# A change to a kernel

A Trainium2 kernel in raw Bass. Each change is traced through the code before it is run; then its result is given, and at the end why.

## The inputs

From the reference program:

~~~python
D_MODEL = 1024
BATCH = 1
SEQ = 512
DEPTH = 1
N_META = 16
EPS = 1e-6
DA_HEADS = 4
DA_HEAD_DIM = 64
DA_V_DIM = 2 * DA_HEAD_DIM
DA_WIDTH = DA_HEADS * DA_V_DIM
ROPE_THETA = 500000.0
ROPE_DIM = DA_HEAD_DIM // 4
Q_BLOCK = 128
GLA_HEADS = 4
GLA_DK = 64
GLA_DV = 128
GLA_WIDTH = GLA_HEADS * GLA_DV
GLA_GATE_RANK = 16
GLA_TAU = 16.0
GLA_CHUNK = 64
MIX_WIDTH = DA_WIDTH + GLA_WIDTH
IN_SIZES = (DA_HEADS * 2 * DA_HEAD_DIM, DA_HEADS * 2 * DA_HEAD_DIM, DA_WIDTH, GLA_HEADS * GLA_DK, GLA_HEADS * GLA_DK, GLA_WIDTH, GLA_WIDTH, GLA_GATE_RANK, GLA_GATE_RANK)
IN_WIDTH = sum(IN_SIZES)
PEER_HEADS = 8
PEER_NKEYS = 128
PEER_EXPERTS = PEER_NKEYS * PEER_NKEYS
PEER_KEY_DIM = 128
PEER_TOPK = 16
PEER_BLOCK = 256
POOL_WINDOWS = (2, 4, 8, 16)
N_POOL_GROUPS = 4
D_POOL = D_MODEL // 2
POOL_GROUP = D_POOL // N_POOL_GROUPS
N_HEADS = 8
D_LAT = D_MODEL // 8
N_IDX_HEADS = 8
D_IDX = 32
INDEX_SCALE = (N_IDX_HEADS ** -0.5) * (D_IDX ** -0.5)
ATTN_SCALE = D_LAT ** -0.5
def setup_inputs(seed=0):
    out = dict(first_inputs(seed))
    for name, value in second_inputs(seed + 1).items():
        if name != "x":
            out[name + "_2"] = value
    return out
def setup_inputs(seed=0):
    import zlib
    import numpy as np
    out = dict(_drawn_inputs(seed))
    spreads = {}
    factors = {'gla_norm_w': 2.697, 'b_gate_2': 8.0, 'kv_norm_g_2': 3.579}
    for name, (base, spread) in spreads.items():
        noise = np.random.default_rng([zlib.crc32(name.encode()), seed]).standard_normal(out[name].shape)
        drawn = base * np.exp(spread * noise) if base else spread * noise
        out[name] = jnp.asarray(drawn.astype(out[name].dtype))
    for name, factor in factors.items():
        out[name] = (out[name] * factor).astype(out[name].dtype)
    return out
~~~

## The kernel

This version passes the check below. Parts that the changes do not touch are left out, as marked.

~~~python
import collections
import itertools
import math
from contextlib import ExitStack
import numpy as np
import concourse.bass as bass
from concourse import mybir
F32 = mybir.dt.float32
F32R = mybir.dt.float32r
BF16 = mybir.dt.bfloat16
U32 = mybir.dt.uint32
ALU = mybir.AluOpType
ACT = mybir.ActivationFunctionType
AX = mybir.AxisListType
P = 128
# ... lines 16 to 18 left out
NT = T // P
META = 16
TM = META + T
# ... lines 22 to 29 left out
DA_HEADS, DA_DIM, DA_V = 4, 64, 128
# ... lines 31 to 36 left out
CONSTS = {}
def _const_layout():
    at = 0
    for name, width in (("ident", P), ("causal", P), ("causal_fill", P), ("iota", P), ("sum_f", P + 2),
# ... lines 41 to 47 left out
def const_table():
# ... lines 49 to 57 left out
    put("ident", np.eye(P, dtype=np.float32))
# ... lines 59 to 79 left out
class Chain:
# ... lines 81 to 90 left out
    def end_loop(self, turns):
        assert self.n - self.start == self.per_turn, (self.n - self.start, self.per_turn)
        self.n = self.start + self.per_turn * turns
        self.turn = None
SEMAPHORES = []
class Scope:
# ... lines 97 to 100 left out
    def sem(self, name):
        sem = self.nc.alloc_semaphore(f"{self.name}_{name}")
# ... lines 103 to 106 left out
class WeightRing:
# ... lines 108 to 125 left out
    def round_hi(self, act, n, slot, turn, width=BANK, rows=SLAB):
        act.wait_ge(self.landed[slot], (turn + 1) * 16)
        act.wait_ge(self.slot_free, n + 1)
        act.activation(self.hi[:, slot, :rows, :width], self.raw[:, slot, :rows, :width], ACT.Copy)\
# ... lines 130 to 146 left out
class Gemm:
    def __init__(self, s, ring, bank, name="", banks=NBANK):
        self.ring, self.bank, self.banks = ring, bank, banks
        self.tile_done, self.bank_free = s.sem(name + "tile_done"), s.sem(name + "bank_free")
        self.slab0, self.tile0 = ring.next, 0
    def plan(self, blocks, turns=1):
# ... lines 153 to 162 left out
        if turns > 1:
# ... lines 164 to 167 left out
        self.slab0 += turns * per[0]
        self.tile0 += turns * per[1]
# ... lines 170 to 223 left out
    def take(self, eng, b, use, turn=0):
# ... lines 225 to 254 left out
    def on_vector(self, dve, chain, use, front=None):
# ... lines 256 to 270 left out
class NormColumns:
    def __init__(self, s, rows, meta, gain_col, hi, lo, ident, bank, xs=None, junk=None,
# ... lines 273 to 276 left out
        self.meta, self.gain, self.hi, self.lo, self.ident, self.bank = meta, gain_col, hi, lo, ident, bank
# ... lines 278 to 286 left out
    def on_scalar(self, act, ready, between=None, after_1=None):
# ... lines 288 to 292 left out
        for k in range(KD):
            act.wait_ge(self.turned, k + 1)
            act.activation(self.hi[:, k, self.cols], self.bank[:, (k + self.turn) % NBANK, :], ACT.Copy,
# ... lines 296 to 328 left out
    def on_tensor(self, pe):
        def turn_token(t, k):
            last = pe.transpose(self.bank[:, (k + self.turn) % NBANK, t * P:(t + 1) * P],
                                self.xs[:, t, k * P:(k + 1) * P], self.ident)
            if t == NT - 1:
                last.then_inc(self.turned, 1)
        def turn_meta(b):
            for k in range(KD):
                last = pe.transpose(self.bank[:, b, k * META:(k + 1) * META],
                                    self.xs[0:META, NT, k * P:(k + 1) * P], self.ident[0:META, 0:META])
# ... lines 339 to 354 left out
def phase_project_1(nc, bank, const, io, life):
    with ExitStack() as ctx:
# ... lines 357 to 377 left out
        S = {n: s.sem(n) for n in names}
        lam_in, lam_prod, lam_sum, lam = (L[n] for n in ("lam_in", "lam_prod", "lam_sum", "lam"))
        ident = const[:, CONSTS["ident"][0]:CONSTS["ident"][1]]
        with ExitStack() as first:
            f = Scope(nc, first, "pn")
            h, junk = f.sb("h", [P, NT + 1, D]), f.sb("junk", [P, D])
            norm = NormColumns(f, h[:, 0:NT, :], h[0:META, NT, :], gain, xh, xl, ident, bank, xs=h, junk=junk,
# ... lines 385 to 452 left out
        def _(act):
# ... lines 454 to 472 left out
            for g in range(4):
                act.wait_ge(S["b_done"], g + 1)
                at_end = CHUNK - 1 if g < 2 else 0
                act.activation(ends[:, g, :], bank[:, SIDE + 1 + g % 2, :]
                               .rearrange("p (c i) -> p c i", i=CHUNK)[:, :, at_end], ACT.Copy)
# ... lines 478 to 488 left out
            for g in range(4):
                act.wait_ge(S["k_turned"], g + 1)
                act.activation(ksT[:, g, :, :].rearrange("p t c -> p (t c)"), bank[:, SIDE + 1 + g % 2, :], ACT.Copy)\
                    .then_inc(S["k_taken"], 1)
            act.wait_ge(S["k_turned"], 5)
            act.activation(kmT[:, :], bank[0:META, SIDE + 1, 0:GK], ACT.Copy).then_inc(S["k_taken"], 1)
            act.wait_ge(S["decayed"], 1)
            for i in range(4):
                round_to(v_b["slab0"] + i + 2)
                if i == 0:
                    act.wait_ge(S["kv_done"], 1)
                    for m in range(2):
                        last = act.activation(st[:, m, 0, :], bank[:, SIDE, m * GLA_DV:(m + 1) * GLA_DV], ACT.Copy,
                                              scale=decay_m[:, m:m + 1])
                    last.then_inc(S["kv_taken"], 1)
                for n in (2 * i, 2 * i + 1):
                    d, cp, half = chunk_units[n]
                    act.wait_ge(S["kv_done"], n + 2)
                    for j in range(2):
                        for m in range(2):
# ... lines 509 to 512 left out
                            last = act.activation(st[:, g, to, :],
                                                  bank[:, SIDE + (n + 1) % 3, (j * 2 + m) * GLA_DV:(j * 2 + m + 1) * GLA_DV],
                                                  ACT.Copy, scale=decay[:, g, ch:ch + 1])
# ... lines 516 to 522 left out
        def _(pe):
# ... lines 524 to 560 left out
            for g in range(4):
# ... lines 562 to 564 left out
                for t in range(NT):
                    last = pe.transpose(bank[:, SIDE + 1 + g % 2, t * P:(t + 1) * P], ks[:, g, t * P:(t + 1) * P], ident)
# ... lines 567 to 569 left out
            for m in range(2):
                last = pe.transpose(bank[0:META, SIDE + 1, m * P:(m + 1) * P], km[:, m, :], ident)
# ... lines 572 to 746 left out
            dve.sem_inc(S["states"], 1)
            def take_output(u):
                t, hp = u // 2, u % 2
                dve.wait_ge(S["o_done"], u + 1)
                out = L["mix_g"][:, t, :].rearrange("p (m hp v) -> p m hp v", m=2, hp=2)[:, :, hp, :]
                dve.tensor_copy(out, bank[:, SIDE + u % 3, 0:2 * GLA_DV].rearrange("p (m v) -> p m v", m=2))\
                    .then_inc(S["o_taken"], 1)
            for u in range(4):
                take_output(u)
            take(gr_b)
            dve.wait_ge(S["lam_landed"], 16 * 4)
            dve.wait_ge(S["norm_w_landed"], 16)
            for n in range(2):
                chain(dve.tensor_tensor(lam_prod[:, n, :], lam_in[:, 2 * n, :], lam_in[:, 2 * n + 1, :], ALU.mult))
            dve.tensor_reduce(lam_sum[:, :], lam_prod[:, :, :], AX.X, ALU.add).then_inc(S["lam_done"], 1)
            for u in range(4, 8):
                take_output(u)
            dve.wait_ge(S["lam_exp"], 1)
            chain(dve.tensor_tensor(lam[:, 0:1], lam[:, 1:2], lam[:, 0:1], ALU.subtract))
            chain(dve.tensor_scalar(lam[:, 0:1], lam[:, 0:1], -LAM_INIT, None, ALU.add))
def first_slab(i):
    return (i + KD // 2 // SLAB) % (KD // SLAB)
def phase_diff_attention(nc, bank, const, io, life):
    with ExitStack() as ctx:
        s = Scope(nc, ctx, "da")
        q, k, km, v, vm, mix, mix_g, gr = (life[n] for n in ("q", "k", "k_m", "v", "v_m", "mix", "mix_g", "gr"))
        qT = s.sb("qT", [P, DA_HEADS, T])
        kT = s.sb("kT", [P, DA_HEADS, TM])
        norm_w, sq, lam = life["norm_w"], s.sb("sq", [P, NT * GLA_HEADS, GLA_DV]), life["lam"]
        ss, root = s.sb("ss", [P, NT * GLA_HEADS]), s.sb("root", [P, NT * GLA_HEADS])
        p = s.sb("p", [P, 2, 2, TM])
        a = s.sb("a", [P, 2, TM])
        aT = s.sb("aT", [P, 2, T])
        aTm = s.sb("aTm", [META, 2, P])
        nmax, total, inv = s.sb("nmax", [P, 4]), s.sb("total", [P, 4]), s.sb("inv", [P, 4])
        q_ready, k_ready = s.sem("q_ready"), s.sem("k_ready")
        squared, mean, rooted = s.sem("squared"), s.sem("mean"), s.sem("rooted")
        q_turned, k_turned = s.sem("q_turned"), s.sem("k_turned")
        scored, maxed, exped, pair_done = s.sem("scored"), s.sem("maxed"), s.sem("exped"), s.sem("pair_done")
        diffed, a_turned, aT_ready = s.sem("diffed"), s.sem("a_turned"), s.sem("aT_ready")
        o_done, o_taken = s.sem("o_done"), s.sem("o_taken")
        vec, own_squared = s.sem("vector_steps"), s.sem("own_squared")
        ident = const[:, CONSTS["ident"][0]:CONSTS["ident"][1]]
        turns = [(hd, t) for hd in range(DA_HEADS) for t in range(NT)]
        def pair(r, c):
            return 2 * c
        def scores_of(r, c):
            return bank[:, pair(r, c):pair(r, c) + 2, :].rearrange("p b n -> p (b n)")[:, 0:TM]
        O_BANK, M_BANK, W_BANK = 4, 5, 6
        LINEAR_FROM = 4
        block = s.block()
        ring, out_ss = life["ring"], life["out_ss"]
        @block.sync
        def _(sp):
            for n in range(SLOTS):
                ring.load(sp, n, n, weight_slab(io["w_out"], first_slab(n), 0))
        @block.gpsimd
        def _(pool):
            ring.open_raw(pool)
            for n in range(SLOTS - 1):
                ring.take_lo(pool, n, n)
        @block.scalar
        def _(act):
            for hd in range(DA_HEADS):
                act.wait_ge(q_turned, hd + 1)
                act.activation(qT[:, hd, :], bank[:, hd, :], ACT.Copy, scale=DA_DIM ** -0.5).then_inc(q_ready, 1)
            act.activation(sq[:, :, :].rearrange("p (t h) v -> p t h v", t=NT),
                           mix_g[:, :, :].rearrange("p t (h v) -> p t h v", h=GLA_HEADS), ACT.Square)\
                .then_inc(squared, 1)
            for r in range(len(turns) + 5):
                if r >= 5:
                    hd, t = turns[r - 5]
                    act.wait_ge(o_taken, r - 4)
                    act.activation(sq[:, 0, :], mix[:, t, hd * DA_V:(hd + 1) * DA_V], ACT.Square,
                                   accum_out=out_ss[:, t * DA_HEADS + hd:t * DA_HEADS + hd + 1]).then_inc(own_squared, 1)
                    act.wait_ge(own_squared, r - 4)
                if 6 <= r < 6 + SLOTS - 1:
                    ring.round_hi(act, r - 6, r - 6, 0)
                if 3 <= r < len(turns) + 3:
                    e = r - 3
                    act.wait_ge(a_turned, e + 1)
                    if e >= 2:
                        act.wait_ge(o_done, e - 1)
                    act.activation(aTm[:, e % 2, :], bank[0:META, M_BANK, 0:P], ACT.Copy)
                    act.activation(aT[:, e % 2, :], bank[:, W_BANK + e % 2, :], ACT.Copy).then_inc(aT_ready, 1)
                if r == 1:
                    act.wait_ge(mean, 1)
                    act.activation(root[:, :], ss[:, :], ACT.Sqrt).then_inc(rooted, 1)
                if r < len(turns):
                    for c in range(2):
                        u = 2 * r + c
                        act.wait_ge(maxed, u + 1)
                        if r >= 2:
                            act.wait_ge(diffed, r - 1)
                        act.activation(p[:, r % 2, c, :], scores_of(r, c), ACT.Exp,
                                       bias=nmax[:, u % 4:u % 4 + 1], accum_out=total[:, u % 4:u % 4 + 1])\
                            .then_inc(exped, 1)
        @block.tensor
        def _(pe):
            def columns(b, hd, src, turned):
                for t in range(NT):
                    last = pe.transpose(bank[:, b, t * P:(t + 1) * P], src[:, t, hd * P:(hd + 1) * P], ident)
                last.then_inc(turned, 1)
            ring.open_slots(pe)
            for hd in range(DA_HEADS):
                columns(hd, hd, q, q_turned)
                columns(DA_HEADS + hd, hd, k, k_turned)
            pe.wait_ge(q_ready, 1)
            for hd in range(DA_HEADS):
                last = pe.transpose(bank[:, 0, hd * META:(hd + 1) * META], km[:, hd * P:(hd + 1) * P],
                                    ident[0:META, 0:META])
            last.then_inc(k_turned, 1)
            pe.wait_ge(q_ready, DA_HEADS)
            pe.wait_ge(k_ready, DA_HEADS + 1)
            def score(r, c):
                hd, t = turns[r]
                u = 2 * r + c
                if r:
                    pe.wait_ge(exped, u - 1)
                cc = slice(c * DA_DIM, (c + 1) * DA_DIM)
                b = pair(r, c)
                pe.matmul(bank[:, b, :], qT[cc, hd, t * P:(t + 1) * P], kT[cc, hd, 0:BANK],
                          start=True, stop=True)
                pe.matmul(bank[:, b + 1, 0:TM - BANK], qT[cc, hd, t * P:(t + 1) * P],
# ... lines 871 to 882 stand in the diff
                if e:
                    pe.wait_ge(o_taken, e)
                o = bank[:, O_BANK, 0:DA_V]
                pe.matmul(o, aTm[:, e % 2, :], vm[:, hd * DA_V:(hd + 1) * DA_V], start=True, stop=False)
                for kt in range(NT):
                    last = pe.matmul(o, aT[:, e % 2, kt * P:(kt + 1) * P],
                                     v[:, kt, hd * DA_V:(hd + 1) * DA_V], start=False, stop=kt == NT - 1)
                last.then_inc(o_done, 1)
# ... lines 891 to 902 stand in the diff
            for hd in range(DA_HEADS):
                dve.wait_ge(k_turned, hd + 1)
                dve.tensor_copy(kT[:, hd, META:TM], bank[:, DA_HEADS + hd, :]).then_inc(k_ready, 1)
            dve.wait_ge(k_turned, DA_HEADS + 1)
            dve.tensor_copy(kT[:, :, 0:META],
                            bank[:, 0, 0:DA_HEADS * META].rearrange("p (h m) -> p h m", m=META))\
                .then_inc(k_ready, 1)
            def norm_sums():
                dve.wait_ge(squared, 1)
                chain(dve.tensor_reduce(ss[:, :], sq[:, :, :], AX.X, ALU.add))
                dve.tensor_scalar(ss[:, :], ss[:, :], 1.0 / GLA_DV, EPS, ALU.mult, ALU.add).then_inc(mean, 1)
            def weigh_linear(r):
                n, t = r, r // GLA_HEADS
                o = mix_g[:, t, r % GLA_HEADS * GLA_DV:(r % GLA_HEADS + 1) * GLA_DV]
                last = dve.scalar_tensor_tensor(o, o, root[:, n:n + 1], norm_w[:, :], ALU.mult, ALU.mult)
                if r % GLA_HEADS == GLA_HEADS - 1:
                    chain(last)
                    dve.tensor_tensor(mix_g[:, t, :], mix_g[:, t, :], gr[:, t, :], ALU.mult)
            def take_output(e):
                hd, t = turns[e]
                dve.wait_ge(o_done, e + 1)
                dve.tensor_copy(mix[:, t, hd * DA_V:(hd + 1) * DA_V], bank[:, O_BANK, 0:DA_V])\
                    .then_inc(o_taken, 1)
            def maximum(r, c):
                u = 2 * r + c
                dve.wait_ge(scored, u + 1)
                if u >= 4:
                    dve.wait_ge(exped, u - 3)
                dve.tensor_reduce(nmax[:, u % 4:u % 4 + 1], scores_of(r, c), AX.X, ALU.max, negate=True)\
                    .then_inc(maxed, 1)
            for r in range(len(turns) + 4):
                if r >= 4:
                    take_output(r - 4)
                if r < len(turns):
                    maximum(r, 0)
                if 1 <= r <= len(turns):
                    e = r - 1
                    o = 2 * (e % 2)
                    dve.wait_ge(exped, 2 * e + 2)
                    if e >= 2:
                        dve.wait_ge(a_turned, e - 1)
                    chain(dve.reciprocal(inv[:, o:o + 2], total[:, o:o + 2]))
                    dve.tensor_scalar(a[:, e % 2, :], p[:, e % 2, 0, :], inv[:, o:o + 1], None, ALU.mult)
                    chain(dve.tensor_tensor(inv[:, o + 1:o + 2], inv[:, o + 1:o + 2], lam[:, 0:1], ALU.mult))
                    dve.scalar_tensor_tensor(a[:, e % 2, :], p[:, e % 2, 1, :], inv[:, o + 1:o + 2],
                                             a[:, e % 2, :], ALU.mult, ALU.add).then_inc(diffed, 1)
                if r < len(turns):
                    maximum(r, 1)
                if r == 0:
                    norm_sums()
                if r == LINEAR_FROM:
                    dve.wait_ge(rooted, 1)
                    chain(dve.reciprocal(root[:, :], root[:, :]))
                if LINEAR_FROM <= r:
                    weigh_linear(r - LINEAR_FROM)
class TurnColumns:
    def __init__(self, s, source, hi, lo, ident, bank, name="t_"):
        self.source, self.hi, self.lo, self.ident, self.bank = source, hi, lo, ident, bank
        self.turned, self.hi_done, self.done = s.sem(name + "turned"), s.sem(name + "hi"), s.sem(name + "done")
    def on_tensor(self, pe, ks):
        for k in ks:
            for t in range(NT):
                last = pe.transpose(self.bank[:, 4 + k % 4, t * P:(t + 1) * P], self.source(k, t), self.ident)
            last.then_inc(self.turned, 1)
    def on_scalar(self, act, ks):
        for k in ks:
            act.wait_ge(self.turned, k + 1)
            act.activation(self.hi[:, k, :], self.bank[:, 4 + k % 4, :], ACT.Copy).then_inc(self.hi_done, 1)
    def on_vector(self, dve, ks):
        for k in ks:
            dve.wait_ge(self.hi_done, k + 1)
            dve.tensor_tensor(self.lo[:, k, :], self.bank[:, 4 + k % 4, :], self.hi[:, k, :].bitcast(F32), ALU.subtract)\
                .then_inc(self.done, 1)
PEER_H, PEER_KEYS, PEER_K = 8, 128, 16
HP = 2 * PEER_H
def phase_mix_out(nc, bank, const, io, life):
    dead = list(SEMAPHORES)
    SEMAPHORES.clear()
    SEMAPHORES.extend(life["ring_sems"])
    with ExitStack() as ctx:
# ... lines 983 to 994 left out
        ident = const[:, CONSTS["ident"][0]:CONSTS["ident"][1]]
# ... lines 996 to 1000 left out
        turn = TurnColumns(s, source, xh, xl, ident, bank)
# ... lines 1002 to 1083 left out
def place(nc, name, at, shape, dt=F32):
    with ExitStack() as over:
        if at:
            over.enter_context(nc.sbuf_tensor(f"below_{name}", [P, at], F32))
        return over.enter_context(nc.sbuf_tensor(name, shape, dt))
Programs = collections.namedtuple("Programs", "sync gpsimd scalar tensor vector ahead")
def phase_peer(nc, bank, const, io, life):
    with ExitStack() as ctx:
        s = Scope(nc, ctx, "pe")
        h = life["h"]
        K, B = PEER_K, HP // 4
# ... lines 1095 to 1105 left out
        ident = const[:, CONSTS["ident"][0]:CONSTS["ident"][1]]
# ... lines 1107 to 1119 left out
        with ExitStack() as first:
# ... lines 1121 to 1135 left out
            norm = NormColumns(f, h, None, gain, xh, xl, ident, bank, gain_landed=gain_landed, turn=A_BANK)
# ... lines 1137 to 1149 left out
        S = {n: s.sem(n) for n in names}
# ... lines 1151 to 1291 left out
        def on_scalar(act, ahead):
            def split_hi(i):
# ... lines 1294 to 1296 left out
                act.activation(wh[:, i % RING, :], raw[:, i % RAW, :], ACT.Copy).then_inc(S["w_hi"], 1)
            def take_item(i):
                kind, n = stream[i]
                act.wait_ge(S["item_done"], i + 1)
                if kind == "query":
                    if n >= 2:
                        act.wait_ge(S["scored"], n - 1)
                    act.activation(qT[:, n % 2, :], bank[:, A_BANK + i % 2, :], ACT.Copy).then_inc(S["taken"], 1)
# ... lines 1305 to 1308 left out
            def take_scores(n):
# ... lines 1310 to 1313 left out
                act.activation(sc[:, b % 2, :, :].rearrange("p (t i) k -> p t i k", i=4)[:, :, i, :],
                               bank[:, S_BANK + n % 2, :].rearrange("p (t k) -> p t k", t=NT), ACT.Copy)\
# ... lines 1316 to 1319 left out
            def take_spread(g):
# ... lines 1321 to 1324 left out
                act.activation(slices[:, piece % 2, :, n:n + SPREAD].rearrange("p i n -> p n i"),
                               bank[:, G_BANK + g % 4, :].rearrange("p (n i) -> p n i", n=SPREAD), ACT.Copy)\
                    .then_inc(S["spread_taken"], 1)
            def split_hidden(n):
# ... lines 1329 to 1333 left out
                act.activation(hh[:, n % 4, :], a_in[:, n % 4, :], ACT.Copy).then_inc(S["h_hi"], 1)
# ... lines 1335 to 1351 left out
        def on_tensor(pe):
# ... lines 1353 to 1374 left out
            def turn_picks():
                pe.wait_ge(S["picked"], B)
                pe.wait_ge(S["hot_used"], B)
                for j in range(3):
                    last = pe.transpose(bank[:, G_BANK + j, 0:P], pick[:, NT - 1, j, :], ident)
# ... lines 1380 to 1414 left out
        def on_vector(dve, ahead, own, weigh):
# ... lines 1416 to 1447 left out
            def number_lanes():
                dve.tensor_tensor(cell_f[:, 0, :], ident, iota, ALU.mult)
# ... lines 1450 to 1617 left out
        self.banks, self.before = {}, {}
# ... lines 1619 to 1647 left out
def phase_second(nc, bank, io, life):
    with ExitStack() as ctx:
# ... lines 1650 to 1656 left out
        B = 2 * X
# ... lines 1658 to 1670 left out
        score = over("score", B + 18688, [P, NT, TM])
# ... lines 1672 to 1713 left out
        S = {n: s.sem(n) for n in names}
        w_landed = [s.sem(f"w_landed{k}") for k in range(RAW)]
        taken_by = {"act": S["act_taken"], "dve": S["dve_taken"]}
        ident = const[:, CONSTS["ident"][0]:CONSTS["ident"][1]]
# ... lines 1718 to 1723 left out
        norm_2 = NormColumns(Scope(nc, ctx, "s2b"), h, None, gain_2, fh, fl, ident, bank, xs_2, junk_2,
# ... lines 1725 to 1733 left out
        I_BANK, C_BANK, M_BANK = 4, 6, 7
        SC_BANK, T_BANK, O_BANK, PM_BANK = 4, 6, 7, 3
# ... lines 1736 to 1843 left out
        def split_hi(act, i):
# ... lines 1845 to 1847 left out
            act.activation(wh[:, i % RING, 0:width(i)], raw[:, i % RAW, 0:width(i)], ACT.Copy)\
# ... lines 1849 to 1852 left out
        def on_scalar(act):
            def take(i):
# ... lines 1855 to 1867 left out
                elif kind == "weigh":
                    act.activation(wiT[:, :], got[0:IDX_H, :], ACT.Copy).then_inc(S["act_taken"], 1)
                else:
# ... lines 1871 to 1875 left out
                    if len(banks) == 2:
                        act.activation(dst[:, 0:HM], got[:, 0:HM], ACT.Copy)
                        act.activation(dst[:, HM:TM], bank[:, banks[1], 0:HM], ACT.Copy).then_inc(S["act_taken"], 1)
                    else:
                        act.activation(dst, got, ACT.Copy).then_inc(S["act_taken"], 1)
# ... lines 1881 to 1888 left out
            def attend(n):
                if n >= 4:
# ... lines 1891 to 1893 left out
                    act.activation(oh[:, hd, t * P:(t + 1) * P], bank[:, O_BANK, 0:P], ACT.Copy)\
                        .then_inc(S["o_hi"], 1)
                if 3 <= n <= NP + 2:
# ... lines 1897 to 1901 left out
                    act.activation(pTm[:, e % 2, :], bank[0:META, PM_BANK, 0:P], ACT.Copy)
                    act.activation(pT[:, e % 2, 0:(t + 1) * P], bank[:, T_BANK, 0:(t + 1) * P], ACT.Copy)\
# ... lines 1904 to 1939 left out
            for k in range(2):
                for t in range(2):
                    act.activation(xs[:, t, halves[k]], xg[:, t, halves[k]], ACT.Copy, scale=rstd[:, 1, t:t + 1])\
                        .then_inc(S["scaled_a"], 1)
            for k in range(KD):
                act.wait_ge(S["x_turned"], k + 1)
                act.activation(xh[:, k, tokens], bank[:, k, :], ACT.Copy, scale=gain[:, k:k + 1]).then_inc(S["x_hi"], 1)
            act.wait_ge(S["small_landed"], 16 * 5)
            for i in range(N):
# ... lines 1949 to 1963 left out
                if i == at["q", 4]:
                    act.wait_ge(S["c_back"], 1)
                    act.activation(cT[:, META:TM], bank[:, C_BANK, :], ACT.Copy)
                    act.activation(cT[:, 0:META], bank[:, M_BANK, 0:META], ACT.Copy).then_inc(S["c_ready"], 1)
                if i == MIX_AT:
                    act.wait_ge(S["summed"], len(units))
                    for g in range(POOL_GROUPS):
                        act.wait_ge(S["mixed"], g + 1)
                        act.activation(ph[:, g, :], bank[:, 4 + g, :], ACT.Copy, scale=scale[:, g:g + 1])\
                            .then_inc(S["mixed_hi"], 1)
                if i == at["yb", 0]:
                    act.wait_ge(S["conv_done"], 1)
                    act.wait_ge(S["o_lo"], NP)
                    act.activation(vh[:, :, :], conv, ACT.Copy).then_inc(S["conv_hi"], 1)
                if kind == "yc":
                    for d in (2 * n, 2 * n + 1):
                        act.wait_ge(S["summed_c"], d + 1)
                        act.activation(mh[:, d, :], m_sum[:, d, :], ACT.Copy).then_inc(S["m_hi"], 1)
# ... lines 1982 to 1984 left out
                if kind == "up":
                    act.wait_ge(S["hidden"], n + 1)
                    act.activation(ah[:, n, :], hid[:, n % 2, :], ACT.Copy).then_inc(S["a_hi"], 1)
            last_stats.on_scalar(act, lambda e, t: e.wait_ge(S["h_done"], NT + t + 1))
        def on_tensor(pe):
# ... lines 1990 to 2074 left out
            def attend(n):
# ... lines 2076 to 2092 left out
                if 2 <= n <= NP + 1:
# ... lines 2094 to 2098 left out
                    pe.transpose(bank[0:META, PM_BANK, 0:P], p[:, e % 3, 0:META], ident)
                    for kt in range(t + 1):
                        last = pe.transpose(bank[:, T_BANK, kt * P:(kt + 1) * P],
                                            p[:, e % 3, META + kt * P:META + (kt + 1) * P], ident)
# ... lines 2103 to 2115 left out
            def turn_half(e):
                pe.wait_ge(S["scaled_a"], 2 * (e + 1))
                pe.wait_ge(S["scaled_v"], 2 * (e + 1))
                for k in range(e * PART, (e + 1) * PART):
                    for t in range(NT):
                        last = pe.transpose(bank[:, k, t * P:(t + 1) * P], xs[:, t, k * P:(k + 1) * P], ident)
                    last.then_inc(S["x_turned"], 1)
            turn_half(0)
            for i in range(N):
# ... lines 2125 to 2137 left out
                if i == 0:
                    pe.wait_ge(S["scaled_m"], 1)
                    for k in range(KD):
                        last = pe.transpose(bank[:, I_BANK, k * META:(k + 1) * META],
                                            xs[0:META, NT, k * P:(k + 1) * P], ident[0:META, 0:META])
                    last.then_inc(S["x_turned"], 1)
                if i == at["q", 0]:
                    pe.wait_ge(S["act_taken"], plan.count[at["weigh", 0]])
                    for t in range(NT):
                        pe.transpose(bank[:, C_BANK, t * P:(t + 1) * P], craw[:, META + t * P:META + (t + 1) * P],
                                     ident)
                    pe.transpose(bank[0:META, M_BANK, 0:P], craw[:, 0:META], ident)
                    for t in range(NT):
                        last = pe.transpose(bank[:, M_BANK, P + t * IDX_H:P + (t + 1) * IDX_H],
                                            wiT[:, t * P:(t + 1) * P], ident[0:IDX_H, 0:IDX_H])
                    last.then_inc(S["c_turned"], 1)
                if i == at["q", 3]:
                    pe.wait_ge(S["c_done"], NT + 1)
                    for t in range(NT):
                        pe.transpose(bank[:, C_BANK, t * P:(t + 1) * P], c[:, t, :], ident)
                    pe.transpose(bank[:, M_BANK, 0:META], cm[:, :], ident[0:META, 0:META]).then_inc(S["c_back"], 1)
# ... lines 2159 to 2182 left out
        def on_vector(dve):
            chain = Chain(dve, S["vector_steps"])
            def index_sum(n):
                t, hd = units[n]
                dve.wait_ge(S["relued"], n + 1)
                got, acc = rel[:, n % 2, 0:seen(t)], score[:, t, 0:seen(t)]
# ... lines 2189 to 2194 left out
            def own_scores():
                dve.wait_ge(S["summed"], len(units))
                for t in range(NT):
                    own = score[:, t, META + t * P:seen(t)]
                    last = dve.tensor_tensor(own, own, causal, ALU.mult)
                chain(last)
                for t in range(NT):
                    own = score[:, t, META + t * P:seen(t)]
                    last = dve.tensor_tensor(own, own, causal_fill, ALU.add)
                chain(last)
            def strike_8():
                for t in range(NT):
                    last = dve.max(best[:, t, :], score[:, t, 0:seen(t)])
                chain(last)
                for t in range(NT):
                    work = score[:, t, 0:seen(t)]
                    last = dve.match_replace(work, best[:, t, :], work, NEG)
                chain(last)
            def make_bias():
                for t in range(NT):
                    last = dve.tensor_scalar(bias[:, t, 0:seen(t)], score[:, t, 0:seen(t)], 2 * NEG / 3, 1.0,
# ... lines 2216 to 2330 left out
            for i in range(N):
# ... lines 2332 to 2342 left out
                if i == at["q", 1]:
                    dve.wait_ge(S["c_turned"], 1)
                    dve.tensor_scalar(wi[:, :, :],
                                      bank[:, M_BANK, P:P + NT * IDX_H].rearrange("p (t h) -> p t h", t=NT),
                                      INDEX_SCALE, None, ALU.mult).then_inc(S["wi_ready"], 1)
                    dve.tensor_copy(cm[:, :], bank[0:META, M_BANK, 0:P])
# ... lines 2349 to 2401 left out
        bank = whole.enter_context(nc.psum_tensor("bank", [P, NBANK, BANK], F32))
# ... lines 2403 to 2516 left out
~~~

## The check

Each version is built for the chip and then run in the instruction-level simulator with its race detector on. The run must end, and the outputs must be finite and agree with the reference within bounds. A version can fail by a data race, a semaphore race, a deadlock, NaN or inf, wrong values, a read of memory that it has not written, or a refusal by the build. The simulator fills memory that was never written with NaN and refuses most reads of bytes that still belong to an earlier tile.

## Change 1, to the kernel above

~~~diff
--- before.py
+++ after.py
@@ -871,12 +871,14 @@
                           kT[cc, hd, BANK:TM], start=True, stop=True).then_inc(scored, 1)
             def turn_weights(e):
                 pe.wait_ge(diffed, e + 1)
+                if e >= 2:
+                    pe.wait_ge(aT_ready, e - 1)
+                for kt in range(NT):
+                    pe.transpose(bank[:, W_BANK + e % 2, kt * P:(kt + 1) * P],
+                                 a[:, e % 2, META + kt * P:META + (kt + 1) * P], ident)
+            def turn_meta_weights(e):
                 pe.wait_ge(aT_ready, e)
-                pe.transpose(bank[0:META, M_BANK, 0:P], a[:, e % 2, 0:META], ident)
-                for kt in range(NT):
-                    last = pe.transpose(bank[:, W_BANK + e % 2, kt * P:(kt + 1) * P],
-                                        a[:, e % 2, META + kt * P:META + (kt + 1) * P], ident)
-                last.then_inc(a_turned, 1)
+                pe.transpose(bank[0:META, M_BANK, 0:P], a[:, e % 2, 0:META], ident).then_inc(a_turned, 1)
             def weigh_values(e):
                 hd = turns[e][0]
                 pe.wait_ge(aT_ready, e + 1)
@@ -891,12 +893,14 @@
             for r in range(len(turns) + 3):
                 if r < len(turns):
                     score(r, 0)
-                if r >= 3:
-                    weigh_values(r - 3)
+                if 2 <= r <= len(turns) + 1:
+                    turn_weights(r - 2)
                 if r < len(turns):
                     score(r, 1)
                 if 2 <= r <= len(turns) + 1:
-                    turn_weights(r - 2)
+                    turn_meta_weights(r - 2)
+                if r >= 3:
+                    weigh_values(r - 3)
         @block.vector
         def _(dve):
             chain = Chain(dve, vec)
~~~

### Trace

1. The diff, hunk by hunk.
- Hunk 1a: `turn_weights(e)` keeps `diffed >= e+1`, now waits `aT_ready >= e-1` for `e >= 2`, writes only bank `W_BANK + e % 2` (6 or 7), and increments nothing.
- Hunk 1b: new `turn_meta_weights(e)` waits `aT_ready >= e`, transposes `a[:, e % 2, 0:META]` into bank 5 and carries the `a_turned` increment.
- Hunk 2: PE order per trip changes from score0, weigh(r-3), score1, turn(r-2) to score0, turn(r-2), score1, meta(r-2), weigh(r-3).

2. Counts. There are 4 × NT(4) = 16 turns, and PE runs r = 0..18. Turn and meta run for r = 2..17 (e = 0..15), weigh for r = 3..18 (e = 0..15). `a_turned` still gets one increment per e, 16 in total. Operands, shapes and banks are the old ones, so legality and space are unchanged.

3. Does `a_turned` still cover banks 6/7? The increment sits on the meta transpose, issued after the four W transposes. The Trainium skill, "TensorE: Matmul & The Clock Gate", states that matmuls start and end in program order, a transpose being a matmul, so one increment on the last is sound. ACT's `wait_ge(a_turned, e + 1)` covers both its bank reads. DVE's `wait_ge(a_turned, e - 1)` before rewriting `a[:, e % 2]` follows meta(e-2), the last reader of that slot.

4. Can turn(e) overwrite a W bank ACT still reads? The previous reader of that bank is `activation(aT[:, e % 2, :], bank[:, W_BANK + e % 2, :])` for e-2, which takes `aT_ready` to e-1. For e=2 the wait is 1, for e=9 it is 8, for e=15 it is 14; each matches. For e=0,1 banks 6 and 7 last held k transposes, read by DVE's `kT` copies, and `pe.wait_ge(k_ready, DA_HEADS + 1)` precedes the loop. While PE writes one W bank, ACT's copy for e-1 reads the other.

5. Bank 5. meta(e) waits `aT_ready >= e`, the count after ACT's copies for e-1. The `aTm` copy of bank 5 precedes the `aT` copy that increments, and the Trainium skill, "PSUM — Partial Sum Buffer", states the ScalarE queue is strict FIFO. The wait is the one that guarded this transpose before, on the same count. For e=0 it is `>= 0` and `k_ready` covers the bank.

6. Is `a[:, e % 2, 0:META]` written before meta(e) reads it? meta(e) has no `diffed` wait of its own, but turn(e) earlier in the same trip executed `pe.wait_ge(diffed, e + 1)`, under the identical range condition. DVE cannot rewrite the slot until `a_turned >= e+1`.

7. Deadlock? Each PE wait of trip r, against its producer:
- score(r,0): `exped >= 2r-1`, from ACT trip r-1.
- turn(r-2): `diffed >= r-1`, from DVE trip r-1, which needs `exped >= 2r-2` (ACT trip r-2) and `a_turned >= r-3` (PE trip r-2). Earlier in that DVE trip, `take_output(r-5)` needs weigh(r-5), PE trip r-2, and `maximum(r-1,0)` needs PE trip r-1. Its `aT_ready >= r-3` comes from ACT trip r-1.
- score(r,1): `exped >= 2r`, ACT trip r-1, c=1, needing `maxed` from DVE trip r-1 and `diffed >= r-2`.
- meta(r-2): `aT_ready >= r-2`, ACT trip r (e = r-3). That needs `a_turned >= r-2` (PE trip r-1), `o_done >= r-4` (weigh(r-5), PE trip r-2), and before it `o_taken >= r-4` (`take_output(r-5)`, DVE trip r-1).
- weigh(r-3): `aT_ready >= r-2` as above; `o_taken >= r-3` from `take_output(r-4)`, first in DVE trip r, needing `o_done >= r-3` from weigh(r-4), now the end of PE trip r-1. DVE trip r-1 ends with `maximum(r-1,1)`, fed by PE trip r-1.

Every producer depends only on PE work from trips before r. With r=5: meta(3) needs `aT_ready >= 3`, ACT trip 5 needs `o_taken >= 1`, DVE trip 4 needs weigh(0) from PE trip 3. At r=18 weigh(15) needs `aT_ready >= 16` (ACT trip 18, `a_turned >= 16` from PE trip 17) and `o_taken >= 15` (DVE trip 18, `o_done >= 15` from trip 17). ACT's `round_hi` waits concern the ring, opened by `ring.open_slots(pe)` before the loop. No cycle forms.

8. Does moving weigh disturb its data? Its lines stay contiguous, so the bank 4 group (`start=True` through `stop`) is not interleaved. `aT[:, e % 2]` is rewritten only after `act.wait_ge(o_done, e - 1)`, and bank 4 is guarded by `o_taken >= e`. Both are counts, independent of position.

9. Semaphores. `a_turned`, `o_done` and `scored` each have PE as sole incrementer, in index order, so each waited value names one increment.

10. No fault was found. The riskiest new access is the early write of bank `W_BANK + e % 2`, closed by `pe.wait_ge(aT_ready, e - 1)`; next is ACT's read of it through the later transpose's `a_turned`, closed by PE's completion order. The version should pass.

Verdict before the run: it passes the check (chance of passing: 90 in 100).

### Result

The version passed the check.

## Why change 1 passed

A near version failed with a data race:

~~~text
PsumBankConflict: PSUM bank conflict (core 0): Activation READ(bank) and the earlier PE WRITE(bank) both use PSUM bank 5, partitions 0-31, and nothing orders them: the earlier instruction is PE instruction #1121 and engine Activation is only synchronized with PE instructions through #1118.
Prior Instruction I-2290 :  PE Matmult wait:S[da_diffed]>=2 out=[dt.float32@bank_set+2688:[[4096, 16], [1, 128]]] in=[dt.float32@b1c_const_set:[[2452, 128], [1, 128]], dt.float32@da_a_set+528:[[1056, 128], [1, 16]]] start_tensor_calc=True stop_tensor_calc=True is_transpose=True tile_size=(128, 32) tile_position=(0, 0) 
[cut]
~~~

From that version to this one:

~~~diff
--- before.py
+++ after.py
@@ -828,5 +828,5 @@
                     if e >= 2:
                         act.wait_ge(o_done, e - 1)
-                    act.activation(aTm[:, e % 2, :], bank[0:META, M_BANK, e % 2 * P:(e % 2 + 1) * P], ACT.Copy)
+                    act.activation(aTm[:, e % 2, :], bank[0:META, M_BANK, 0:P], ACT.Copy)
                     act.activation(aT[:, e % 2, :], bank[:, W_BANK + e % 2, :], ACT.Copy).then_inc(aT_ready, 1)
                 if r == 1:
@@ -874,9 +874,10 @@
                 if e >= 2:
                     pe.wait_ge(aT_ready, e - 1)
-                pe.transpose(bank[0:META, M_BANK, e % 2 * P:(e % 2 + 1) * P], a[:, e % 2, 0:META], ident)
                 for kt in range(NT):
-                    last = pe.transpose(bank[:, W_BANK + e % 2, kt * P:(kt + 1) * P],
-                                        a[:, e % 2, META + kt * P:META + (kt + 1) * P], ident)
-                last.then_inc(a_turned, 1)
+                    pe.transpose(bank[:, W_BANK + e % 2, kt * P:(kt + 1) * P],
+                                 a[:, e % 2, META + kt * P:META + (kt + 1) * P], ident)
+            def turn_meta_weights(e):
+                pe.wait_ge(aT_ready, e)
+                pe.transpose(bank[0:META, M_BANK, 0:P], a[:, e % 2, 0:META], ident).then_inc(a_turned, 1)
             def weigh_values(e):
                 hd = turns[e][0]
@@ -897,4 +898,6 @@
                 if r < len(turns):
                     score(r, 1)
+                if 2 <= r <= len(turns) + 1:
+                    turn_meta_weights(r - 2)
                 if r >= 3:
                     weigh_values(r - 3)
~~~

The change loosens one wait, `aT_ready >= e` to `aT_ready >= e - 1`, and only for the transposes into `W_BANK + e % 2`. Those alternate between banks 6 and 7, so the last reader of the bank is ACT's `aT` copy for e-2, which raises `aT_ready` to e-1. Bank 5 has no second bank, and there the change could have broken. `turn_meta_weights` keeps `pe.wait_ge(aT_ready, e)`, so PE writes `M_BANK` only after ACT's copies for e-1.

The near version put the meta transpose under the looser wait and alternated columns, `e % 2 * P:(e % 2 + 1) * P`, inside bank 5. The message names that write: I-2290 waits `da_diffed >= 2`, so e = 1, and offset 2688 = 5 × 512 + 128 is bank 5, column 128. At e = 1 no `aT_ready` wait applies. The Activation read is cut from the message; the only ACT read of bank 5 in this phase is the `aTm` copy, and those for e >= 1 wait `a_turned >= 2`, which follows that write, so it is the copy for e = 0 at columns 0:128. The message has ACT synchronized only through PE #1118, and the write is #1121.

The deciding rule is in the Trainium skill, "PSUM — Partial Sum Buffer": two engines on one bank and 32-partition quadrant collide even at disjoint columns, which raises `PSUM_COLLISION` on trn2. The message agrees, naming bank 5, partitions 0-31.

The trace in hindsight. Steps 4 and 5 decided it: `aT_ready >= e - 1` suffices for the alternating banks 6 and 7, and bank 5 keeps `aT_ready >= e`. One clause of step 7 is false: a DVE trip does not always end with `maximum(r, 1)`, since `norm_sums()` follows it at r = 0 and `weigh_linear` from r = 4, with `wait_ge(rooted, 1)` at r = 4. These wait on ACT's `squared` and `rooted`, which ACT raises before its loop and in its trip 1, so no cycle forms. Step 10 ranked the W banks as riskiest, while the near version's conflict was in bank 5, which step 5 closed without stating the bank and quadrant rule. Step 2 took NT = 4 although `T` is left out; the 1056 row of `a` in the message (2 × 528) confirms it. Step 7's remark on the ring rested on left-out `WeightRing` lines; the run ended, so no deadlock arose in the simulator. Steps 3 and 5 rest on skill-stated engine order; a chip was not run.

To carry over. When a wait before a PE write into PSUM is loosened by one turn, check that each destination under it alternates between banks; alternating columns within one bank and quadrant still needs the wait on the previous turn's reader.
